# A change to a kernel

A Trainium2 kernel in Tile for eight cores. Each change is traced through the code before it is run; then its result is given, and at the end why.

## The inputs

From the reference program:

~~~python
D_MODEL = 1024
BATCH = 1
SEQ = 512
DEPTH = 2
CHUNK = 64
N_MIXERS = 2
EPS = 1e-6
A_HEADS = 16
A_HEAD_DIM = 64
A_KV_HEADS = 2
A_GROUP = A_HEADS // A_KV_HEADS
A_WINDOW = 128
A_WINDOW_CHUNKS = A_WINDOW // CHUNK
ROPE_THETA = 500000.0
ROPE_DIM = A_HEAD_DIM // 4
A_Q_COLS = A_HEADS * A_HEAD_DIM
A_KV_COLS = A_KV_HEADS * A_HEAD_DIM
A_IN_COLS = A_Q_COLS + 2 * A_KV_COLS
R_HEADS = 4
R_QK_DIM = D_MODEL // R_HEADS
R_V_DIM = 2 * D_MODEL // R_HEADS
R_ROT_BASE = 10000.0
R_QK_COLS = R_HEADS * R_QK_DIM
R_V_COLS = R_HEADS * R_V_DIM
R_IN_COLS = 2 * R_QK_COLS + 2 * R_V_COLS
D_FF = 2816
CONV_WIDTH = 3
N_A_LAYERS = (DEPTH + 1) // 2
N_B_LAYERS = DEPTH // 2
kernel_name = "hybrid_swa_sink_retention_convffn"
_drawn_inputs = setup_float32
def setup_float32(seed: int = 0) -> dict:
    key = jax.random.key(0)
    ks = jax.random.split(key, 14)
    f32 = jnp.float32
    def w(k, shape, fan_in):
        return jax.random.normal(k, shape, f32) * (fan_in ** -0.5)
    return {
        "x": jax.random.normal(ks[0], (BATCH, SEQ, D_MODEL), f32),
        "norm1_g": 1.0 + 0.02 * jax.random.normal(ks[1], (DEPTH, D_MODEL), f32),
        "norm2_g": 1.0 + 0.02 * jax.random.normal(ks[2], (DEPTH, D_MODEL), f32),
        "attn_w_qkv": w(ks[3], (N_A_LAYERS, D_MODEL, A_IN_COLS), D_MODEL),
        "attn_w_o": w(ks[4], (N_A_LAYERS, A_Q_COLS, D_MODEL), A_Q_COLS),
        "attn_q_gain": 1.0 + 0.02 * jax.random.normal(ks[5], (N_A_LAYERS, A_HEAD_DIM), f32),
        "attn_k_gain": 1.0 + 0.02 * jax.random.normal(ks[6], (N_A_LAYERS, A_HEAD_DIM), f32),
        "attn_sinks": 0.5 * jax.random.normal(ks[7], (N_A_LAYERS, A_HEADS), f32),
        "ret_w_in": w(ks[8], (N_B_LAYERS, D_MODEL, R_IN_COLS), D_MODEL),
        "ret_w_o": w(ks[9], (N_B_LAYERS, R_V_COLS, D_MODEL), R_V_COLS),
        "ffn_w_up": w(ks[10], (DEPTH, D_MODEL, 2 * D_FF), D_MODEL),
        "ffn_conv_w": w(ks[11], (DEPTH, CONV_WIDTH, 1, 2 * D_FF), CONV_WIDTH),
        "ffn_conv_b": 0.01 * jax.random.normal(ks[12], (DEPTH, 2 * D_FF), f32),
        "ffn_w_down": w(ks[13], (DEPTH, D_FF, D_MODEL), D_FF),
    }
def setup_float32(seed=0):
    import zlib
    import numpy as np
    out = dict(_drawn_inputs(seed))
    spreads = {}
    factors = {'attn_q_gain': 8.0,
     'attn_k_gain': 8.0,
     'attn_sinks': 8.0,
     'ffn_conv_b': 4.667,
     'norm2_g': 2.923}
    for name, (base, spread) in spreads.items():
        noise = np.random.default_rng([zlib.crc32(name.encode()), seed]).standard_normal(out[name].shape)
        drawn = base * np.exp(spread * noise) if base else spread * noise
        out[name] = __import__('jax').numpy.asarray(drawn.astype(out[name].dtype))
    for name, factor in factors.items():
        out[name] = (out[name] * factor).astype(out[name].dtype)
    return out
def setup_inputs():
    return {k: jnp.asarray(v).astype(jnp.bfloat16) for k, v in setup_float32(0).items()}
~~~

## The kernel

This version passes the check below.

~~~python
import math
import numpy as np
import concourse.bass as bass
from concourse import mybir
BF = mybir.dt.bfloat16
F32 = mybir.dt.float32
F16 = mybir.dt.float16
ALU = mybir.AluOpType
AF = mybir.ActivationFunctionType
AX = mybir.AxisListType
P = 128
T = 512
D = 1024
NH = 2
TH = T // NH
KT = D // P
EPS = 1e-6
C = 8
FF = 2816
FS = FF // C
MP = [128, 128, 96]
SL = [8, 8, 6]
ALL = ("core_a", "core_b", "hbm")
def input_shard_spec():
    return {
        "attn_w_o": (None, None, ALL),
        "ret_w_o": (None, None, ALL),
        "ffn_w_down": (None, None, ALL),
    }
def _host_tables():
    import ml_dtypes
    f = np.float32
    bf = ml_dtypes.bfloat16
    pos = np.arange(T, dtype=f)
    inv = np.power(f(500000.0), -np.arange(8, dtype=f) * f(2.0) / f(16.0)).astype(f)
    ang = pos[:, None] * inv[None, :]
    ca, sa = np.cos(ang).astype(f), np.sin(ang).astype(f)
    arot = np.concatenate([ca, ca, -sa, sa], axis=1)
    arot = arot.reshape(4, P, 32).transpose(1, 0, 2).reshape(P, 128)
    inv = np.power(f(10000.0), -np.arange(128, dtype=f) * f(2.0) / f(256.0)).astype(f)
    ang = inv[:, None] * pos[None, :]
    rc, rs = np.cos(ang), np.sin(ang)
    ident = np.eye(P, dtype=f)
    pairs = np.zeros((P, 4), f)
    for r in range(C):
        pairs[r, r // 2] = 1
    cb = np.concatenate([ident, np.ones((P, P), f), pairs], axis=1).astype(bf)
    rr = np.concatenate([rc, rs], axis=1).astype(bf)
    lg = np.log1p(-np.power(f(2.0), f(-5.0) - np.arange(4, dtype=f))).astype(f)
    s = np.arange(P)[:, None]
    t = np.arange(T)[None, :]
    ok = (s // 64) <= (t // 64)
    dec = np.where(ok[None], np.exp(lg[:, None, None] * np.abs(t - s)[None].astype(f)), 0.0) / 16.0
    cb = np.concatenate([np.ascontiguousarray(cb).view(f), arot.astype(f)], axis=1)
    return cb, rr, dec.astype(f)
def kernel(tc, ins, outs):
    nc = tc.nc
    out = outs[0]
    x = ins["x"]
    cb_np, rr_np, dec_np = _host_tables()
    cb_d = nc.inline_tensor(cb_np, name="cb_tab")
    rr_d = nc.inline_tensor(rr_np, name="rr_tab")
    dec_d = nc.inline_tensor(dec_np, name="dec_tab")
    sp, ac = nc.sync, nc.scalar
    V, A, PE, G = nc.vector, nc.scalar, nc.tensor, nc.gpsimd
    pid_s = sp.partition_id()
    pid_a = ac.partition_id()
    from contextlib import ExitStack
    es = ExitStack()
    with es:
        ET = mybir.EngineType
        es.enter_context(tc.manual_schedule(engines={ET.PE, ET.DVE, ET.Activation, ET.Pool}))
        cp = es.enter_context(tc.sbuf_pool(name="cp", bufs=1))
        wk = es.enter_context(tc.sbuf_pool(name="wk", bufs=2))
        early_cm = tc.sbuf_pool(name="early", bufs=1)
        ea = early_cm.__enter__()
        pm = es.enter_context(tc.psum_pool(name="pm", bufs=5))
        pst = es.enter_context(tc.psum_pool(name="pst", bufs=2))
        pw = es.enter_context(tc.psum_pool(name="pw", bufs=1))
        def ct(name, shape, dt=BF, tag=None):
            return cp.tile(shape, dt, name=name, tag=tag or name)
        def et(name, shape, dt=BF, bufs=2):
            return ea.tile(shape, dt, name=name, tag=name, bufs=bufs)
        def mm(o, l, r, st, sp_):
            PE.matmul(o, l, r, start=st, stop=sp_)
        wz = ct("wz", [P, 512])
        V.memset(wz[:], 0.0)
        wps = pw.tile([P, 512], F32, name="warm")
        def warm(n, w=512):
            ps = wps
            for _ in range(n):
                mm(ps[:, 0:w], wz[:, 0:P], wz[:, 0:w], True, True)
        xt = [et(f"xt{i}", [P, D], bufs=1) for i in range(4)]
        wq = et("wq", [P, KT, 256], bufs=1)
        wo = ct("wo", [P, KT, P])
        cbf = ct("cb", [P, 258], F32)
        cb = cbf[:, 0:130].bitcast(BF)
        rr = ct("rr", [P, 2, T])
        dec = ct("dec", [P, T], F32)
        xown = ct("xown", [P, 4, P])
        wup = [[ct(f"wup0{ab}", [P, KT, FS]) for ab in range(2)], None]
        wdn = [ct("wdn0", [P, 22, P]), None]
        wri = [ct(f"wri{n}", [P, KT, 256]) for n in range(4)]
        wro = ct("wro", [P, 16, P])
        grow = ct("grow", [10, P])
        grow2 = ct("grow2", [3, P])
        crow = ct("crow", [16, FS])
        gcol = ct("gcol", [P, 2], F32)
        grot = ct("grot", [P, 2, 32], F32)
        arg = ct("arg", [P, 4, 2, 32], F32)
        sk = ct("sk", [P, 2])
        ident = cb[:, 0:128]
        ones = cb[:, 128:256]
        pairs = cb[0:8, 256:260]
        arot = cbf[:, 130:258].rearrange("p (t c) -> p t c", c=32)
        sp.dma_start(out=cbf[:], in_=cb_d[:, :])
        sp.dma_start(out=grow[0:8, :], in_=ins["norm1_g"][0, :].rearrange("(k c) -> k c", c=P))
        for i in range(2):
            sp.dma_start(out=xt[i][:], in_=x[0, i * P:(i + 1) * P, :])
        wqd = ins["attn_w_qkv"]
        kv_a = pid_a // 4
        ac.dma_start(out=wq[:, :, 0:128], in_=wqd[0, :, bass.ds(pid_a * 128, 128)].rearrange("(k p) c -> p k c", p=P))
        ac.dma_start(out=wq[:, :, 128:192], in_=wqd[0, :, bass.ds(kv_a * 64 + 1024, 64)].rearrange("(k p) c -> p k c", p=P))
        sp.dma_start(out=wq[:, :, 192:256], in_=wqd[0, :, bass.ds((pid_s // 4) * 64 + 1152, 64)].rearrange("(k p) c -> p k c", p=P))
        sp.dma_start(out=xt[2][:], in_=x[0, 2 * P:3 * P, :])
        for a, nm_ in enumerate(("attn_q_gain", "attn_k_gain")):
            sp.dma_start(out=grow[8 + a:9 + a, :].rearrange("o (e d) -> o e d", e=2),
                         in_=ins[nm_][0:1, :].unsqueeze(1).broadcast_to([1, 2, 64]))
        sp.dma_start(out=xt[3][:], in_=x[0, 3 * P:4 * P, :])
        sp.dma_start(out=sk[:], in_=ins["attn_sinks"][0:1, bass.ds(pid_s * 2, 2)].broadcast_to([P, 2]))
        for ab in range(2):
            c_ = bass.ds(pid_s * FS + ab * FF, FS)
            sp.dma_start(out=crow[ab * 6:ab * 6 + 6, :], in_=ins["ffn_conv_w"][:, :, 0, c_].rearrange("l t c -> (l t) c"))
            sp.dma_start(out=crow[12 + ab * 2:14 + ab * 2, :], in_=ins["ffn_conv_b"][:, c_])
        sp.dma_start(out=grow2[0:2, :], in_=ins["norm2_g"][0:2, bass.ds(pid_s * 128, 128)])
        sp.dma_start(out=grow2[2:3, :], in_=ins["norm1_g"][1:2, bass.ds(pid_s * 128, 128)])
        sp.dma_start(out=wo[:], in_=ins["attn_w_o"][0].rearrange("(p k) c -> p k c", p=P))
        sp.dma_start(out=xown[:], in_=x[0, :, bass.ds(pid_s * 128, 128)].rearrange("(t p) c -> p t c", p=P))
        def load_up(l):
            for ab in range(2):
                sp.dma_start(out=wup[l][ab][:],
                             in_=ins["ffn_w_up"][l, :, bass.ds(pid_s * FS + ab * FF, FS)].rearrange("(k p) c -> p k c", p=P))
        def load_down(l):
            src = ins["ffn_w_down"][l].rearrange("(r q) c -> r q c", r=C)
            for j in range(3):
                sp.dma_start(out=wdn[l][:, 8 * j:8 * j + SL[j], :],
                             in_=src[:, j * P:j * P + MP[j], :].rearrange("r (p a) c -> r p a c", p=16))
        wrd = ins["ret_w_in"]
        hd_s = pid_s // 2
        def gate(dst, src):
            G.tensor_copy(dst, src)
        def load_ri(n, src=None):
            if src is not None:
                gate(wri[n][0:1, 0, 0:1], src)
            off = [hd_s * 256, hd_s * 256 + 1024, pid_s * 256 + 2048, pid_s * 256 + 4096][n]
            sp.dma_start(out=wri[n][:], in_=wrd[0, :, bass.ds(off, 256)].rearrange("(k p) c -> p k c", p=P))
        def load_rd(src):
            gate(rr[0:1, 0, 0:1], src)
            gate(dec[0:1, 0:1], src)
            sp.dma_start(out=rr[:], in_=rr_d[:, :].rearrange("p (a t) -> p a t", a=2))
            sp.dma_start(out=dec[:], in_=dec_d[bass.ds(hd_s, 1), :, :].rearrange("o p t -> (o p) t"))
        def load_ro(src):
            gate(wro[0:1, 0, 0:1], src)
            sp.dma_start(out=wro[:], in_=ins["ret_w_o"][0].rearrange("(k p) c -> p k c", p=P))
        load_up(0)
        load_ri(1)
        load_ri(0)
        load_down(0)
        warm(11)
        tg = pm.tile([P, 16], BF, name="mm")
        PE.transpose(tg[:, 0:8], grow[0:8, :], ident[0:8, 0:8])
        gc1 = ct("gc1", [P, 8], F32)
        V.tensor_copy(gc1[:], tg[:, 0:8])
        nsk = ct("nsk", [P, 2], F32)
        skf = ct("skf", [P, 2], F32)
        mhalf = ct("mhalf", [P, 3], F32)
        V.memset(mhalf[:], -0.5)
        mexp = ct("mexp", [P, 2, 2], F32)
        V.memset(mexp[:, 0, :], -0.5)
        V.memset(mexp[:, 1, :], -1.0)
        mexp8 = ct("mexp8", [P, 8], F32)
        V.memset(mexp8[:], -0.5)
        epsD = ct("epsD", [P, 2], F32)
        V.memset(epsD[:, 0:1], D * EPS)
        V.memset(epsD[:, 1:2], 512 * EPS)
        dg = [ct("dg0", [P, 3, 3, P]), None]
        wqs = et("wqs", [P, KT, 256], F16, bufs=1)
        id16 = ct("id16", [P, P], F16)
        go = ct("go", [P, NH, KT, TH])
        gx = [ct("gx0", [P, NH, C, TH]), ct("gx1", [P, NH, C, TH]), None]
        gst = [ct(f"gst{i}", [C, NH, TH]) for i in range(4)]
        gh = [ct("gh0", [P, NH, 22, TH], tag="gh"), None]
        late = {}
        groups = [list(range(8))]
        cc = None
        sems = []
        def open_cc(shared, n):
            nonlocal cc
            cm = tc.collective(replica_groups=groups, shared_outs=shared, sems=n)
            cc = cm.__enter__()
            sems[:] = list(cc.sems)
            return cm
        cm1 = open_cc([go[:], gx[0][:], gx[1][:], gst[0][:], gst[1][:], gh[0][:]], 16)
        def send(dst, src, pat, **kw):
            s = sems.pop(0)
            inc = cc.remote_dma_broadcast_einops(dst, src, remote_sem=s, repeat=pat, **kw)
            return s, inc, dst
        def recv(tok):
            s, inc, dst = tok
            cc.wait_inc(s, inc, acquire=[dst])
        xT = et("xT", [P, KT, T], bufs=1)
        qkT = et("qkT", [P, 2, T], F16, bufs=1)
        Vo = et("Vo", [P, 4, 64], bufs=1)
        Ve = et("Ve", [P, 5, 64], bufs=1)
        V.memset(Ve[:, 0, :], 0.0)
        x1 = ct("x1", [P, T], F32, tag="x1")
        x2 = ct("x2", [P, T], F32)
        x3b = ct("x3b", [P, T])
        u = [ct("u0", [P, 6, T + 2], tag="u"), None]
        V.memset(u[0][:, :, 0:2], 0.0)
        kr = ct("kr", [P, 2, T])
        vr = ct("vr", [P, 4, 256])
        g32 = ct("g32", [P, 3], F32)
        cw = ct("cw", [P, 3, 16], F32)
        ss = et("ss", [P, 4], F32, 1)
        rsv = et("rsv", [P, 4], F32, 1)
        sqs = [et(f"sq{i}", [P, 3, 65], F32, 1) for i in range(4)]
        r3s = [et(f"r3{i}", [P, 3], F32, 1) for i in range(4)]
        qbs = [et("qb", [P, 2, 4, 64], F16) for _ in range(2)]
        pqs, trs = {}, {}
        def x_sq(tt):
            junk = et("junk", [P, D], BF, 1)
            A.activation(junk[:], xt[tt][:], AF.Square, accum_out=ss[:, tt:tt + 1])
        def x_tr(tt):
            tr = pm.tile([P, KT, P], BF, name="mm")
            for k in range(KT):
                PE.transpose(tr[:, k, :], xt[tt][:, k * P:(k + 1) * P], ident)
            trs[tt] = tr
        def x_ev(tt, eng):
            (A.copy if eng is A else V.tensor_copy)(xT[:, :, tt * P:(tt + 1) * P], trs[tt][:])
        def x_st(tt):
            G.tensor_scalar(sqs[tt][:, :, 64:65], ss[:, tt:tt + 1].unsqueeze(1).broadcast_to([P, 3, 1]), 64 * EPS / D, 64 * EPS * EPS, ALU.mult, ALU.add)
        def x_rs(tt):
            G.tensor_scalar(rsv[:, tt:tt + 1], ss[:, tt:tt + 1], 1.0 / D, EPS, ALU.mult, ALU.add)
            G.tensor_tensor(rsv[:, tt:tt + 1], rsv[:, tt:tt + 1], mhalf[:, 0:1], ALU.pow)
        def at_qkv(tt):
            pq = pm.tile([P, 256], F32, name="mm")
            for k in range(KT):
                mm(pq[:], xT[:, k, tt * P:(tt + 1) * P], wqs[:, k, :], k == 0, k == KT - 1)
            pqs[tt] = pq
        def n_sq(tt):
            A.activation(sqs[tt][:, :, 0:64], pqs[tt][:, 0:192].rearrange("p (a d) -> p a d", d=64), AF.Square)
        def n_v(tt):
            A.mul(Vo[:, tt, :], pqs[tt][:, 192:256], rsv[:, tt:tt + 1])
        def n_ve(tt):
            G.tensor_copy(Ve[0:64, tt, :], Vo[0:64, tt, :])
            G.tensor_copy(Ve[64:128, tt + 1, :], Vo[64:128, tt, :])
        def n_red(tt):
            V.tensor_reduce(r3s[tt][:], sqs[tt][:], AX.X, ALU.add)
            G.tensor_tensor(r3s[tt][:], r3s[tt][:], mhalf[:], ALU.pow)
        rts = {}
        def n_qb(tt):
            h, i = tt // 2, tt % 2
            pq, qb, r3 = pqs[tt], qbs[h], r3s[tt]
            V.tensor_tensor(qb[:, i, 0:2, :], pq[:, 0:128].rearrange("p (a d) -> p a d", d=64),
                            r3[:, 0:2].unsqueeze(2).broadcast_to([P, 2, 64]), ALU.mult)
            V.tensor_scalar(qb[:, i, 2:4, :], pq[:, 128:192].unsqueeze(1).broadcast_to([P, 2, 64]), r3[:, 2:3], None, ALU.mult)
        def n_t(tt):
            h, i = tt // 2, tt % 2
            qb = qbs[h]
            t1 = et("t1", [P, 4, 16], F32)
            t2 = et("t2", [P, 4, 16], F32)
            q4 = qb[:, i, :, :].rearrange("p (a e) d -> p a e d", e=2)
            ar = lambda c, n: arg[:, tt, :, c:c + n].unsqueeze(2).broadcast_to([P, 2, 2, n])
            v4 = lambda t, c, n: t[:, :, c:c + n].rearrange("p (a e) d -> p a e d", e=2)
            V.tensor_tensor(v4(t1, 0, 16), q4[:, :, :, 0:16], ar(0, 16), ALU.mult)
            V.tensor_tensor(v4(t2, 0, 8), q4[:, :, :, 8:16], ar(16, 8), ALU.mult)
            V.tensor_tensor(v4(t2, 8, 8), q4[:, :, :, 0:8], ar(24, 8), ALU.mult)
            rts[tt] = (t1, t2)
        def n_add(tt):
            t1, t2 = rts[tt]
            V.tensor_tensor(qbs[tt // 2][:, tt % 2, :, 0:16], t1[:], t2[:], ALU.add)
        def s_tr(h):
            qb = qbs[h]
            trs2 = [pm.tile([P, 2, P], F16, name="mm") for _ in range(2)]
            for i in range(2):
                for a in range(2):
                    PE.transpose(trs2[a][:, i, :], qb[:, i, 2 * a:2 * a + 2, :].rearrange("p a d -> p (a d)"), id16[:])
            sl = slice(h * TH, (h + 1) * TH)
            V.tensor_scalar(qkT[:, 1, sl], trs2[1][:].rearrange("p i t -> p (i t)"), gcol[:, 1:2], None, ALU.mult)
            A.activation(qkT[:, 0, sl], trs2[0][:].rearrange("p i t -> p (i t)"), AF.Copy, scale=gcol[:, 0:1])
        sst = [dict(mx=et("mx", [P, 2, 2], F32), nm=et("nm", [P, 2, 2], F32), sm=et("sm", [P, 2, 2], F32),
                    ex=et("ex", [P, 2, 2], F32), p=et("p", [P, 2, 2, P], BF), sc=[]) for _ in range(2)]
        def s_mm(h):
            for hd in range(2):
                s_ = pm.tile([P, 2, P], F32, name="mm")
                sst[h]["sc"].append(s_)
                q0, k0 = qkT[hd * 64:hd * 64 + 64, 0, :], qkT[hd * 64:hd * 64 + 64, 1, :]
                if h == 0:
                    V.memset(s_[0:64, 0, 64:128], -1e30)
                for i in range(2):
                    t0 = (2 * h + i) * P
                    mm(s_[64:128, i, :], q0[:, t0 + 64:t0 + 128], k0[:, t0:t0 + 128], True, True)
                    mm(s_[0:64, i, 0:64], q0[:, t0:t0 + 64], k0[:, t0:t0 + 64], True, True)
                    if t0:
                        mm(s_[0:64, i, 64:128], q0[:, t0:t0 + 64], k0[:, t0 - 64:t0], True, True)
        def s_max(h):
            t = sst[h]
            for hd in range(2):
                V.tensor_reduce(t["mx"][:, hd, :], t["sc"][hd][:], AX.X, ALU.max)
                V.tensor_scalar(t["nm"][:, hd, :], t["mx"][:, hd, :], -8.0, nsk[:, hd:hd + 1], ALU.mult, ALU.min)
        def s_exp(h, hd):
            t = sst[h]
            for i in range(2):
                A.activation(t["p"][:, hd, i, :], t["sc"][hd][:, i, :], AF.Exp, bias=t["nm"][:, hd, i:i + 1], scale=8.0,
                             accum_out=t["sm"][:, hd, i:i + 1])
            A.activation(t["ex"][:, hd, :], t["nm"][:, hd, :], AF.Exp, bias=skf[:, hd:hd + 1])
        def s_nrm(h):
            t = sst[h]
            V.tensor_tensor(t["sm"][:], t["sm"][:], t["ex"][:], ALU.add)
            t["ri"] = et("ri", [P, 2, 2], BF)
            with nc.allow_low_precision("softmax weights are bf16"):
                V.reciprocal(t["ri"][:], t["sm"][:])
        def s_spr(h):
            t = sst[h]
            R = pst.tile([P, 2, P], F32, name="st")
            for hd in range(2):
                for i in range(2):
                    mm(R[hd * 64:hd * 64 + 64, i, :], t["ri"][:, hd, i:i + 1].broadcast_to([P, 64]), ident, True, True)
            t["R"] = et("R", [P, 2, P], F32)
            A.copy(t["R"][:], R[:])
        def o_tr(h, hd):
            p_ = sst[h]["p"]
            if hd == 0:
                sst[h]["pT"] = et("pT", [P, 2, 2, P], BF)
            tr = pm.tile([P, 2, P], BF, name="mm")
            for i in range(2):
                PE.transpose(tr[:, i, :], p_[:, hd, i, :], ident)
            V.tensor_copy(sst[h]["pT"][:, hd, :, :], tr[:])
        def o_pv(h):
            pT = sst[h]["pT"]
            po = pm.tile([P, 2, P], F32, name="mm")
            for hd in range(2):
                o = po[hd * 64:hd * 64 + 64, :, :]
                for i in range(2):
                    tt = 2 * h + i
                    mm(o[:, i, 64:128], Vo[:, tt, :], pT[:, hd, i, 64:128], True, True)
                    mm(o[:, i, 0:64], Ve[:, tt, :], pT[:, hd, i, 0:64], True, True)
            sst[h]["po"] = po
        def o_send(h):
            oT = wk.tile([P, TH], BF, name="oT")
            V.tensor_tensor(oT[:], sst[h]["po"][:].rearrange("p i t -> p (i t)"), sst[h]["R"][:].rearrange("p i t -> p (i t)"), ALU.mult)
            return send(go[:, h, :, :], oT[:], "R (p a) f -> S (R p) a f", sizes={"p": 16})
        xg_t = {}
        def out_mm(h, tok):
            recv(tok)
            ps = pm.tile([P, TH], F32, name="mm")
            for i in range(2):
                tt = 2 * h + i
                mm(ps[:, i * P:(i + 1) * P], xown[:, tt, :], ident, i == 0, False)
            for k in range(KT):
                mm(ps[:], wo[:, k, :], go[:, h, k, :], False, k == KT - 1)
            return ps
        def xu_pay(h, ps, xprev, xn, gi):
            sl = slice(h * TH, (h + 1) * TH)
            pay = wk.tile([P, TH], BF, name="pay")
            sq = wk.tile([P, TH], BF, name="sqx")
            if xprev is None:
                V.tensor_scalar(pay[:], ps[:], g32[:, gi:gi + 1], None, ALU.mult)
                A.activation(sq[:], ps[:], AF.Square)
                V.tensor_copy(xn[:, sl], ps[:])
            else:
                V.scalar_tensor_tensor(pay[:], ps[:], g32[:, gi:gi + 1], xg_t[h][:], ALU.mult, ALU.add)
                V.tensor_tensor(xn[:, sl], ps[:], xprev[:, sl], ALU.add)
                A.activation(sq[:], xn[:, sl], AF.Square)
            return send(gx[gi][:, h, :, :], pay[:], "R p f -> S p R f"), sq
        def xu_st(h, xn, sq, sti, gnext=None):
            sl = slice(h * TH, (h + 1) * TH)
            st = pst.tile([P, TH], F32, name="st")
            mm(st[0:1, :], ones[:, 0:1], sq[:], True, True)
            pay2 = wk.tile([1, TH], BF, name="pay2")
            A.copy(pay2[:], st[0:1, :])
            tok = send(gst[sti][:, h, :], pay2[:], "R p f -> S (R p) f")
            if gnext is not None:
                xg_t[h] = wk.tile([P, TH], F32, name="xg")
                A.mul(xg_t[h][:], xn[:, sl], g32[:, gnext:gnext + 1])
            return tok, pay2
        def rs_a(h, tok, sti, sq=False):
            if tok is not None:
                recv(tok)
            st = pst.tile([P, 2], F32, name="st")
            for i in range(2):
                mm(st[:, i:i + 1], gst[sti][:, h, i * P:(i + 1) * P], ones[0:8, 0:1], True, True)
            n = 2 if sq else 1
            xe = wk.tile([P, 2], F32, name="xe")
            A.activation(xe[:], st[:], AF.Identity, bias=epsD[:, 0:1])
            rb = wk.tile([P, n, 2], BF, name=f"rb{n}")
            G.tensor_tensor(rb[:], xe[:].unsqueeze(1).broadcast_to([P, n, 2]), mexp[:, 0:n, :], ALU.pow)
            return rb
        def rs_b(rb, n):
            bc = pst.tile([P, n, TH], F32, name="st")
            for a in range(n):
                for i in range(2):
                    mm(bc[:, a, i * P:(i + 1) * P], rb[:, a, i:i + 1].broadcast_to([P, P]), ident, True, True)
            r = wk.tile([P, n, TH], F32, name=f"rstd{n}")
            A.copy(r[:], bc[:])
            return r
        class Up:
            def __init__(self, l, h, gi, fast=(), nota=()):
                self.l, self.h, self.gi, self.fast, self.nota = l, h, gi, fast, nota
                self.b, self.cb, self.ta, self.ga, self.toks = {}, {}, {}, {}, []
                self.o = 2 + h * TH
                self.up = lambda j: u[l][0:MP[j], 2 * j:2 * j + 2, :]
                self.c = lambda j, ab, tap: ccol(l, j, ab, tap)
            def mm(self, j, ab):
                if j in self.fast:
                    self.b[j, ab] = pm.tile([P, TH], F32, name="mm")
                    dst = self.b[j, ab][0:MP[j], :]
                else:
                    if ab == 0:
                        self.b[j] = pm.tile([P, 2, TH], F32, name="mm")
                    dst = self.b[j][0:MP[j], ab, :]
                for k in range(KT):
                    mm(dst, wup[self.l][ab][:, k, j * P:j * P + MP[j]], gx[self.gi][:, self.h, k, :], k == 0, k == KT - 1)
            def ev1(self, j, ab):
                o, mp = self.o, MP[j]
                V.tensor_tensor(self.up(j)[:, ab, o:o + TH], self.b[j, ab][0:mp, :], self.r[0:mp, 0, :], ALU.mult)
            def ev(self, j):
                o, mp = self.o, MP[j]
                V.tensor_tensor(self.up(j)[:, :, o:o + TH], self.b[j][0:mp, :, :], self.r[0:mp, 0, :].unsqueeze(1).broadcast_to([mp, 2, TH]), ALU.mult)
                if j in self.nota:
                    return
                self.ta[j] = wk.tile([P, TH], F32, name="cva")
                A.mul(self.ta[j][0:mp, :], self.up(j)[:, 0, o:o + TH], self.c(j, 0, 2))
            def conv(self, j, ab, dgt):
                mp, o = MP[j], self.o
                ps = pm.tile([P, TH], F32, name="mm")
                for tap in range(3):
                    mm(ps[0:mp, :], dgt[0:mp, tap, 0:mp], self.up(j)[:, ab, o - 2 + tap:o - 2 + tap + TH], tap == 0, tap == 2)
                return ps
            def cbm(self, j):
                self.cb[j] = self.conv(j, 1, dg[self.l][:, j, :, :])
            def cam(self, j, dgt):
                self.ta[j] = self.conv(j, 0, dgt)
            def gelu(self, j):
                mp = MP[j]
                self.ga[j] = wk.tile([P, TH], BF, name="ga")
                A.activation(self.ga[j][0:mp, :], self.ta[j][0:mp, :], AF.Gelu, bias=self.c(j, 0, 3))
            def tap(self, j, eng=None):
                eng = eng or V
                mp, o = MP[j], self.o
                ta = self.ta[j]
                eng.scalar_tensor_tensor(ta[0:mp, :], self.up(j)[:, 0, o - 1:o - 1 + TH], self.c(j, 0, 1), ta[0:mp, :], ALU.mult, ALU.add)
                eng.scalar_tensor_tensor(ta[0:mp, :], self.up(j)[:, 0, o - 2:o - 2 + TH], self.c(j, 0, 0), ta[0:mp, :], ALU.mult, ALU.add)
                self.gelu(j)
            def prod(self, j):
                mp = MP[j]
                hb = wk.tile([P, TH], BF, name=f"hb{j}")
                V.scalar_tensor_tensor(hb[0:mp, :], self.cb[j][0:mp, :], self.c(j, 1, 3), self.ga[j][0:mp, :], ALU.add, ALU.mult)
                self.toks.append(send(gh[self.l][:, self.h, 8 * j:8 * j + SL[j], :], hb[0:mp, :], "R (p a) f -> S (R p) a f", sizes={"p": 16}))
        def ccol(l, j, ab, tap):
            c_ = 12 + ab * 2 + l if tap == 3 else ab * 6 + l * 3 + tap
            return cw[0:MP[j], j, c_:c_ + 1]
        def make_diag(l, js):
            for j in js:
                for tap in range(3):
                    V.tensor_scalar(dg[l][0:MP[j], j, tap, :], ident[0:MP[j], :], ccol(l, j, 1, tap), None, ALU.mult)
        def ffn_up(l, toks, gi, sti, hooks, fast=()):
            hk = lambda n: hooks.get(n, lambda: None)()
            ua, ub = Up(l, 0, gi), Up(l, 1, gi, fast, (1,) if fast else ())
            recv(toks[0][0])
            ua.mm(0, 0)
            rb = rs_a(0, toks[0][1], sti)
            ua.mm(0, 1)
            ua.mm(1, 0)
            ua.r = rs_b(rb, 1)
            ua.ev(0)
            ua.mm(1, 1)
            hk("rst")
            ua.tap(0)
            hk("banks")
            ua.ev(1)
            ua.mm(2, 0)
            hk("scale")
            hk("pay")
            ua.cbm(0)
            ua.prod(0)
            ua.mm(2, 1)
            hk("st")
            ua.tap(1)
            ua.ev(2)
            ua.cbm(1)
            ua.prod(1)
            recv(toks[1][0])
            ub.mm(0, 0)
            rb = rs_a(1, toks[1][1], sti)
            ua.cbm(2)
            ua.tap(2)
            ub.mm(0, 1)
            ua.prod(2)
            ub.r = rs_b(rb, 1)
            ub.ev(0)
            ub.mm(1, 0)
            ub.mm(1, 1)
            ub.tap(0)
            ub.ev(1)
            ub.mm(2, 0)
            ub.cbm(0)
            ub.prod(0)
            return ua, ub
        def down_mm(l, h, ps, j, tok):
            recv(tok)
            for k in range(8 * j, 8 * j + SL[j]):
                mm(ps[:], wdn[l][:, k, :], gh[l][:, h, k, :], k == 0, k == 21)
        class Ret:
            def __init__(self, h):
                self.h = h
                self.sl = slice(h * TH, (h + 1) * TH)
                self.b = {}
            def proj(self, n, ms=(0, 1)):
                h = self.h
                if 0 in ms:
                    self.b[n] = pm.tile([P, 2, TH], F32, name="mm")
                for m in ms:
                    for k in range(KT):
                        if n == 2:
                            mm(self.b[n][:, m, :], gx[1][:, h, k, m * P:(m + 1) * P], wri[2][:, k, :], k == 0, k == KT - 1)
                        else:
                            mm(self.b[n][:, m, :], wri[n][:, k, m * P:(m + 1) * P], gx[1][:, h, k, :], k == 0, k == KT - 1)
            def rot(self, n):
                sl = self.sl
                raw = lt("rawqk", [P, 2, TH], BF)
                V.tensor_tensor(raw[:], self.b[n][:], self.r[:, n, :].unsqueeze(1).broadcast_to([P, 2, TH]), ALU.mult)
                co, si = rr[:, 0, sl], rr[:, 1, sl]
                if n == 0:
                    self.qr = lt("qr", [P, 2, TH], BF)
                dst = [self.qr[:, 0, :], self.qr[:, 1, :]] if n == 0 else [kr[:, 0, sl], kr[:, 1, sl]]
                ta = lt("rta", [P, 2, TH], BF)
                tb = lt("rtb", [P, 2, TH], BF)
                V.tensor_tensor(ta[:], raw[:], co.unsqueeze(1).broadcast_to([P, 2, TH]), ALU.mult)
                V.tensor_tensor(tb[:], raw[:], si.unsqueeze(1).broadcast_to([P, 2, TH]), ALU.mult)
                V.tensor_tensor(dst[0], ta[:, 0, :], tb[:, 1, :], ALU.subtract)
                V.tensor_tensor(dst[1], ta[:, 1, :], tb[:, 0, :], ALU.add)
            def vev(self):
                A.copy(vr[:, 2 * self.h:2 * self.h + 2, :], self.b[2][:])
            def gev(self):
                self.gs = lt("gs", [P, 2, TH], F32)
                self.th = lt("th", [P, 2, TH], F32)
                V.tensor_tensor(self.gs[:], self.b[3][:], self.r[:, 0, :].unsqueeze(1).broadcast_to([P, 2, TH]), ALU.mult)
                A.activation(self.th[:], self.gs[:], AF.Tanh, scale=0.5)
            def gate(self):
                V.scalar_tensor_tensor(self.gs[:], self.th[:], 1.0, self.gs[:], ALU.add, ALU.mult)
            def score(self):
                h = self.h
                self.nj = 2 * (h + 1)
                self.sds = []
                for j0 in range(0, self.nj, 2):
                    ps = pm.tile([P, 2, TH], F32, name="mm")
                    los = [max(0, j * P - h * TH) for j in (j0, j0 + 1)]
                    for e in range(2):
                        j, n = j0 + e, TH - los[e]
                        for m in range(2):
                            mm(ps[:, e, 0:n], kr[:, m, j * P:(j + 1) * P], self.qr[:, m, los[e]:TH], m == 0, m == 1)
                    for e in range(2):
                        j, lo, n = j0 + e, los[e], TH - los[e]
                        d0 = h * TH + lo - j * P
                        sd = lt(f"sd{j}", [P, TH], BF)
                        V.tensor_tensor(sd[:, 0:n], ps[:, e, 0:n], dec[:, d0:d0 + n], ALU.mult)
                        self.sds.append((sd, lo, n))
            def pv(self):
                h = self.h
                pay = lt("payr", [P, 2, TH], BF)
                self.sq = lt("sqo", [P, 2, TH], BF)
                bank = pm.tile([P, 2, TH], F32, name="mm")
                for m in range(2):
                    for j in range(self.nj):
                        sd, lo, n = self.sds[j]
                        mm(bank[:, m, lo:TH], vr[:, j, m * P:(m + 1) * P], sd[:, 0:n], j == 0, j == self.nj - 1)
                V.scalar_tensor_tensor(pay[:], self.gs[:], 0.5 * math.sqrt(512.0), bank[:], ALU.mult, ALU.mult)
                A.activation(self.sq[:], bank[:], AF.Square)
                self.tg = send(late["gr"][:, h, :, :, :], pay[:], "R p m f -> S p R m f")
            def stat(self, keep=None):
                st = pst.tile([P, TH], F32, name="st")
                for m in range(2):
                    mm(st[0:1, :], ones[:, 0:1], self.sq[:, m, :], m == 0, m == 1)
                pay2 = wk.tile([1, TH], BF, name="pay2")
                A.copy(pay2[:], st[0:1, :])
                if keep is not None:
                    keep.append(pay2)
                self.ts = send(gst[2][:, self.h, :], pay2[:], "R p f -> S (R p) f")
            def out_st(self):
                h = self.h
                recv(self.ts)
                st = pst.tile([P, 2, 4], F32, name="st")
                for i in range(2):
                    mm(st[:, i, :], gst[2][:, h, i * P:(i + 1) * P], pairs, True, True)
                xe = wk.tile([P, 8], F32, name="xe8")
                A.activation(xe[:], st[:].rearrange("p i a -> p (i a)"), AF.Identity, bias=epsD[:, 1:2])
                self.rt = wk.tile([P, 8], F32, name="rt8")
                G.tensor_tensor(self.rt[:], xe[:], mexp8[:], ALU.pow)
            def out_b(self, i):
                h = self.h
                if i == 0:
                    recv(self.tg)
                    self.banks = []
                bank = pm.tile([P, 4, P], F32, name="mm")
                self.banks.append(bank)
                for a in range(4):
                    for k in range(4):
                        kk = 4 * a + k
                        mm(bank[:, a, :], late["gr"][:, h, kk // 2, kk % 2, i * P:(i + 1) * P], wro[:, kk, :], k == 0, k == 3)
            def out_s(self):
                self.rs = []
                for i in range(2):
                    sc = lt(f"rsc{i}", [P, 4, P], BF)
                    V.tensor_tensor(sc[:], self.banks[i][:], self.rt[:, 4 * i:4 * i + 4].unsqueeze(2).broadcast_to([P, 4, P]), ALU.mult)
                    self.rs.append(sc)
            def out_a(self):
                ps = pm.tile([P, TH], F32, name="mm")
                for i in range(2):
                    for a in range(4):
                        mm(ps[:, i * P:(i + 1) * P], self.rs[i][:, a, :], ident, a == 0, a == 3)
                return ps
        def fin_mm(h, pss, j, toks):
            recv(toks[j])
            for i in range(2):
                for k in range(8 * j, 8 * j + SL[j]):
                    mm(pss[i][:], gh[1][:, h, k, i * P:(i + 1) * P], wdn[1][:, k, :], False, k == 21)
        def fin_res(h):
            pss = [pm.tile([P, P], F32, name="mm") for _ in range(2)]
            for i in range(2):
                tt = 2 * h + i
                mm(pss[i][:], x3b[:, tt * P:(tt + 1) * P], ident, True, False)
            return pss
        def fin_out(h, pss):
            for i in range(2):
                tt = 2 * h + i
                fo = wk.tile([P, P], BF, name=f"fo{h}")
                V.tensor_copy(fo[:], pss[i][:])
                tok = send(late["gf"][:, tt, :, :], fo[:], "R p f -> S p R f")
                recv(tok)
                sp.dma_start(out=out[0, tt * P:(tt + 1) * P, :], in_=late["gf"][:, tt, :, :].rearrange("p r f -> p (r f)"))
        H2 = range(NH)
        V.tensor_copy(id16[:], ident)
        x_sq(0)
        x_tr(0)
        x_ev(0, V)
        x_sq(1)
        x_tr(1)
        x_ev(1, V)
        x_st(0)
        x_rs(0)
        x_st(1)
        x_rs(1)
        for k in range(KT):
            if k < 6:
                V.tensor_scalar(wqs[:, k, :], wq[:, k, :], gc1[:, k:k + 1], None, ALU.mult)
            else:
                A.mul(wqs[:, k, :], wq[:, k, :], gc1[:, k:k + 1])
        x_tr(2)
        x_sq(2)
        x_ev(2, V)
        x_st(2)
        at_qkv(0)
        gt_ = pst.tile([P, 2, 16], F32, name="st")
        for a_ in range(2):
            mm(gt_[:, a_, :], ident[0:10, 8 + a_:9 + a_].broadcast_to([10, P]), grow[:, 0:16], True, True)
        for c_, d_, n_ in ((0, 0, 16), (16, 8, 8), (24, 0, 8)):
            V.tensor_copy(grot[:, :, c_:c_ + n_], gt_[:, :, d_:d_ + n_])
        G.tensor_tensor(arg[:], arot.unsqueeze(2).broadcast_to([P, 4, 2, 32]), grot[:].unsqueeze(1).broadcast_to([P, 4, 2, 32]), ALU.mult)
        at_qkv(1)
        n_sq(0)
        n_red(0)
        x_tr(3)
        n_sq(1)
        n_red(1)
        x_sq(3)
        x_ev(3, V)
        tg = pst.tile([P, 16], BF, name="st")
        PE.transpose(tg[:, 0:10], grow[0:10, :], ident[0:10, 0:10])
        x_st(3)
        at_qkv(2)
        at_qkv(3)
        n_qb(0)
        n_v(0)
        V.tensor_copy(gcol[:], tg[:, 8:10])
        n_t(0)
        V.memset(gcol[0:16, :], 1.0)
        V.memset(gcol[64:80, :], 1.0)
        n_sq(2)
        n_qb(1)
        n_v(1)
        n_add(0)
        n_t(1)
        n_red(2)
        n_add(1)
        n_sq(3)
        s_tr(0)
        n_red(3)
        s_mm(0)
        G.tensor_scalar(nsk[:], sk[:], -1.0, None, ALU.mult)
        G.tensor_copy(skf[:], sk[:])
        x_rs(2)
        x_rs(3)
        n_ve(0)
        n_ve(1)
        n_qb(2)
        n_t(2)
        s_max(0)
        s_exp(0, 0)
        s_exp(0, 1)
        n_add(2)
        n_v(2)
        n_qb(3)
        n_t(3)
        n_v(3)
        n_ve(2)
        n_ve(3)
        o_tr(0, 0)
        n_add(3)
        s_nrm(0)
        o_tr(0, 1)
        s_tr(1)
        s_spr(0)
        o_pv(0)
        s_mm(1)
        a = [None, None]
        a[0] = o_send(0)
        s_max(1)
        s_exp(1, 0)
        s_exp(1, 1)
        tg = pst.tile([P, 4], BF, name="st")
        PE.transpose(tg[:, 0:3], grow2[:], ident[0:3, 0:3])
        tg2 = pst.tile([P, 3, 16], BF, name="st")
        for j in range(3):
            PE.transpose(tg2[0:MP[j], j, :], crow[:, j * P:j * P + MP[j]], ident[0:16, 0:16])
        V.tensor_scalar(g32[:, 0:1], tg[:, 0:1], 32.0, None, ALU.mult)
        V.tensor_scalar(g32[:, 1:2], tg[:, 2:3], 32.0, None, ALU.mult)
        V.tensor_scalar(g32[:, 2:3], tg[:, 1:2], 32.0, None, ALU.mult)
        V.tensor_copy(cw[:, 0:2, :], tg2[:, 0:2, :])
        V.tensor_copy(cw[0:96, 2, :], tg2[0:96, 2, :])
        warm(8, 256)
        o_tr(1, 0)
        warm(2, 256)
        o_tr(1, 1)
        s_nrm(1)
        warm(2, 256)
        s_spr(1)
        o_pv(1)
        a[1] = o_send(1)
        A.activation(skf[0:1, 0:1], mhalf[0:1, 0:1], AF.Gelu)
        early_cm.__exit__(None, None, None)
        la = es.enter_context(tc.sbuf_pool(name="late", bufs=1))
        def lt(name, shape, dt=BF, bufs=2):
            return la.tile(shape, dt, name=name, tag=name, bufs=bufs)
        wup[1] = [lt(f"wup1{ab}", [P, KT, FS], bufs=1) for ab in range(2)]
        wdn[1] = lt("wdn1", [P, 22, P], bufs=1)
        dg[1] = lt("dg1", [P, 3, 3, P], bufs=1)
        dga = lt("dga", [P, 2, 3, P], bufs=1)
        b = [[None, None], [None, None]]
        ps = out_mm(0, a[0])
        b[0][0], sq = xu_pay(0, ps, None, x1, 0)
        b[0][1], _ = xu_st(0, x1, sq, 0, 1)
        make_diag(0, [0, 1])
        ps = out_mm(1, a[1])
        b[1][0], sq = xu_pay(1, ps, None, x1, 0)
        b[1][1], p2 = xu_st(1, x1, sq, 0, 1)
        make_diag(0, [2])
        make_diag(1, [0, 1, 2])
        load_rd(p2[0:1, 0:1])
        load_ri(2, p2[0:1, 0:1])
        load_ri(3, p2[0:1, 0:1])
        for t_ in wup[1]:
            gate(t_[0:1, 0, 0:1], p2[0:1, 0:1])
        load_up(1)
        ua, ub = ffn_up(0, b, 0, 0, {})
        ub.mm(2, 1)
        ub.tap(1)
        ub.ev(2)
        ub.cbm(1)
        ub.tap(2)
        ub.prod(1)
        psa = pm.tile([P, TH], F32, name="mm")
        down_mm(0, 0, psa, 0, ua.toks[0])
        ub.cbm(2)
        for j in range(1, 3):
            down_mm(0, 0, psa, j, ua.toks[j])
        d = [[None, None], [None, None]]
        d[0][0], sq = xu_pay(0, psa, x1, x2, 1)
        ub.prod(2)
        psb = pm.tile([P, TH], F32, name="mm")
        down_mm(0, 1, psb, 0, ub.toks[0])
        d[0][1], _ = xu_st(0, x2, sq, 1, 2)
        down_mm(0, 1, psb, 1, ub.toks[1])
        e0, e1 = Ret(0), Ret(1)
        recv(d[0][0])
        e0.proj(1)
        rb = rs_a(0, d[0][1], 1, True)
        down_mm(0, 1, psb, 2, ub.toks[2])
        d[1][0], sq = xu_pay(1, psb, x1, x2, 1)
        e0.proj(0, (0,))
        e0.r = rs_b(rb, 2)
        e0.rot(1)
        e0.proj(0, (1,))
        d[1][1], p2 = xu_st(1, x2, sq, 1, 2)
        e0.rot(0)
        load_ro(p2[0:1, 0:1])
        e0.proj(3)
        e0.gev()
        e0.proj(2, (0,))
        recv(d[1][0])
        recv(d[1][1])
        cm1.__exit__(None, None, None)
        late["gr"] = ct("gr", [P, NH, C, 2, TH])
        late["gf"] = ct("gf", [P, 4, C, P], tag="go")
        gx[2] = ct("gx2", [P, NH, C, TH], tag="gx0")
        gh[1] = ct("gh1", [P, NH, 22, TH], tag="gh")
        late["x3"] = ct("x3", [P, T], F32, tag="x1")
        u[1] = ct("u1", [P, 6, T + 2], tag="u")
        G.memset(u[1][:, :, 0:2], 0.0)
        cm2 = open_cc([late["gr"][:], late["gf"][:], gx[2][:], gst[2][:], gst[3][:], gh[1][:]], 18)
        es.callback(lambda: cm2.__exit__(None, None, None))
        e0.score()
        e0.gate()
        e0.proj(2, (1,))
        e0.vev()
        e1.proj(1, (0,))
        e0.pv()
        e1.proj(1, (1,))
        rb = rs_a(1, None, 1, True)
        for j in (1, 2):
            for tap in range(3):
                V.tensor_scalar(dga[0:MP[j], j - 1, tap, :], ident[0:MP[j], :], ccol(1, j, 0, tap), None, ALU.mult)
        e1.proj(0)
        e0.stat(src := [])
        for j in range(3):
            gate(wdn[1][0:1, 8 * j, 0:1], src[0][0:1, 0:1])
        load_down(1)
        e1.r = rs_b(rb, 2)
        e1.rot(1)
        e1.rot(0)
        e1.proj(3)
        e0.out_st()
        e0.out_b(0)
        e0.out_b(1)
        e0.out_s()
        e1.gev()
        e1.proj(2, (0,))
        ps = e0.out_a()
        g = [[None, None], [None, None]]
        g[0][0], sq = xu_pay(0, ps, x2, late["x3"], 2)
        e1.gate()
        e1.score()
        e1.proj(2, (1,))
        e1.vev()
        g[0][1], _ = xu_st(0, late["x3"], sq, 3)
        e1.pv()
        e1.stat()
        A.copy(x3b[:, 0:TH], late["x3"][:, 0:TH])
        def h_banks():
            e1.out_b(0)
            e1.out_b(1)
        def h_pay():
            ps = e1.out_a()
            g[1][0], h_pay.sq = xu_pay(1, ps, x2, late["x3"], 2)
        def h_st():
            g[1][1], _ = xu_st(1, late["x3"], h_pay.sq, 3)
            A.copy(x3b[:, TH:T], late["x3"][:, TH:T])
        ua, ub = ffn_up(1, g, 2, 3, {"rst": e1.out_st, "banks": h_banks, "scale": e1.out_s, "pay": h_pay, "st": h_st}, (2,))
        ub.ev1(2, 0)
        ub.cam(1, dga[:, 0, :, :])
        ub.gelu(1)
        ub.cbm(1)
        ub.mm(2, 1)
        ub.prod(1)
        ub.ev1(2, 1)
        ub.cam(2, dga[:, 1, :, :])
        ub.gelu(2)
        ub.cbm(2)
        ub.prod(2)
        pa = fin_res(0)
        for j in range(3):
            fin_mm(0, pa, j, ua.toks)
        fin_out(0, pa)
        pb = fin_res(1)
        for j in range(3):
            fin_mm(1, pb, j, ub.toks)
        fin_out(1, pb)
~~~

## The check

Each version is built for the chip and then run in the instruction-level simulator with its race detector on. The run must end, and the outputs must be finite and agree with the reference within bounds. A version can fail by a data race, a semaphore race, a deadlock, NaN or inf, wrong values, a read of memory that it has not written, or a refusal by the build. The simulator fills memory that was never written with NaN and refuses most reads of bytes that still belong to an earlier tile. Tile gives a tile its slot at its first write; tiles of one tag take their slots in the order in which the code first writes them, while other ready work may be reordered; a deadlock over slots is found when the kernel is built.

## Change 1, to the kernel above

~~~diff
--- before.py
+++ after.py
@@ -432,6 +432,9 @@
                     return
                 self.ta[j] = wk.tile([P, TH], F32, name="cva")
                 A.mul(self.ta[j][0:mp, :], self.up(j)[:, 0, o:o + TH], self.c(j, 0, 2))
+            def ta1(self, j):
+                self.ta[j] = wk.tile([P, TH], F32, name="cva")
+                A.mul(self.ta[j][0:MP[j], :], self.up(j)[:, 0, self.o:self.o + TH], self.c(j, 0, 2))
             def conv(self, j, ab, dgt):
                 mp, o = MP[j], self.o
                 ps = pm.tile([P, TH], F32, name="mm")
@@ -467,9 +470,10 @@
                     V.tensor_scalar(dg[l][0:MP[j], j, tap, :], ident[0:MP[j], :], ccol(l, j, 1, tap), None, ALU.mult)
         def ffn_up(l, toks, gi, sti, hooks, fast=()):
             hk = lambda n: hooks.get(n, lambda: None)()
-            ua, ub = Up(l, 0, gi), Up(l, 1, gi, fast, (1,) if fast else ())
+            ua, ub = Up(l, 0, gi), Up(l, 1, gi, fast)
             recv(toks[0][0])
             ua.mm(0, 0)
+            hk("first")
             rb = rs_a(0, toks[0][1], sti)
             ua.mm(0, 1)
             ua.mm(1, 0)
@@ -621,9 +625,9 @@
                     for a in range(4):
                         mm(ps[:, i * P:(i + 1) * P], self.rs[i][:, a, :], ident, a == 0, a == 3)
                 return ps
-        def fin_mm(h, pss, j, toks):
+        def fin_mm(h, pss, j, toks, iis=(0, 1)):
             recv(toks[j])
-            for i in range(2):
+            for i in iis:
                 for k in range(8 * j, 8 * j + SL[j]):
                     mm(pss[i][:], gh[1][:, h, k, i * P:(i + 1) * P], wdn[1][:, k, :], False, k == 21)
         def fin_res(h):
@@ -632,8 +636,8 @@
                 tt = 2 * h + i
                 mm(pss[i][:], x3b[:, tt * P:(tt + 1) * P], ident, True, False)
             return pss
-        def fin_out(h, pss):
-            for i in range(2):
+        def fin_out(h, pss, iis=(0, 1)):
+            for i in iis:
                 tt = 2 * h + i
                 fo = wk.tile([P, P], BF, name=f"fo{h}")
                 V.tensor_copy(fo[:], pss[i][:])
@@ -756,7 +760,6 @@
         wup[1] = [lt(f"wup1{ab}", [P, KT, FS], bufs=1) for ab in range(2)]
         wdn[1] = lt("wdn1", [P, 22, P], bufs=1)
         dg[1] = lt("dg1", [P, 3, 3, P], bufs=1)
-        dga = lt("dga", [P, 2, 3, P], bufs=1)
         b = [[None, None], [None, None]]
         ps = out_mm(0, a[0])
         b[0][0], sq = xu_pay(0, ps, None, x1, 0)
@@ -828,9 +831,6 @@
         e0.pv()
         e1.proj(1, (1,))
         rb = rs_a(1, None, 1, True)
-        for j in (1, 2):
-            for tap in range(3):
-                V.tensor_scalar(dga[0:MP[j], j - 1, tap, :], ident[0:MP[j], :], ccol(1, j, 0, tap), None, ALU.mult)
         e1.proj(0)
         e0.stat(src := [])
         for j in range(3):
@@ -855,7 +855,6 @@
         e1.vev()
         g[0][1], _ = xu_st(0, late["x3"], sq, 3)
         e1.pv()
-        e1.stat()
         A.copy(x3b[:, 0:TH], late["x3"][:, 0:TH])
         def h_banks():
             e1.out_b(0)
@@ -866,22 +865,24 @@
         def h_st():
             g[1][1], _ = xu_st(1, late["x3"], h_pay.sq, 3)
             A.copy(x3b[:, TH:T], late["x3"][:, TH:T])
-        ua, ub = ffn_up(1, g, 2, 3, {"rst": e1.out_st, "banks": h_banks, "scale": e1.out_s, "pay": h_pay, "st": h_st}, (2,))
+        ua, ub = ffn_up(1, g, 2, 3, {"first": e1.stat, "rst": e1.out_st, "banks": h_banks, "scale": e1.out_s, "pay": h_pay, "st": h_st}, (2,))
+        ub.tap(1)
         ub.ev1(2, 0)
-        ub.cam(1, dga[:, 0, :, :])
-        ub.gelu(1)
+        ub.ta1(2)
         ub.cbm(1)
+        pa = fin_res(0)
+        fin_mm(0, pa, 0, ua.toks)
         ub.mm(2, 1)
         ub.prod(1)
+        ub.tap(2)
         ub.ev1(2, 1)
-        ub.cam(2, dga[:, 1, :, :])
-        ub.gelu(2)
+        fin_mm(0, pa, 1, ua.toks)
+        fin_mm(0, pa, 2, ua.toks, (0,))
+        fin_out(0, pa, (0,))
         ub.cbm(2)
         ub.prod(2)
-        pa = fin_res(0)
-        for j in range(3):
-            fin_mm(0, pa, j, ua.toks)
-        fin_out(0, pa)
+        fin_mm(0, pa, 2, ua.toks, (1,))
+        fin_out(0, pa, (1,))
         pb = fin_res(1)
         for j in range(3):
             fin_mm(1, pb, j, ub.toks)
~~~

### Trace

1. The hunks in order.
 - `ta1` is added to `Up`: one "cva" tile from `wk` and one ScalarE multiply of `u`.
 - In `ffn_up`, `ub` loses `nota=(1,)`, so `ub.ev(1)` also makes a "cva" tile. A hook "first" follows `ua.mm(0, 0)`.
 - `fin_mm` and `fin_out` gain `iis`. `recv(toks[j])` stays at the top of `fin_mm`, outside the `iis` loop.
 - `dga` and its six-instruction fill go.
 - `e1.stat()` moves into hook "first" (tags "st", "pay2", and `gst[2]` with one semaphore).
 - The tail: `ub.tap(1)`, `ub.ta1(2)` and `ub.tap(2)` replace `cam`/`gelu`. `fin_res(0)` moves up, and `fin_mm(0, pa, 2, ...)` is called twice, with `(0,)` and `(1,)`.

2. Does anything still read `dga`? Its readers were the two `ub.cam` calls, and both are deleted. `cam` remains defined but uncalled. SBUF use falls. This closes.

3. Does each new tap have a written `ta`? For j=1, `self.nota` is now `()`, so `ub.ev(1)` passes `if j in self.nota` and runs `A.mul(self.ta[j]...)` before `ub.tap(1)`. For j=2, `ub.ev1(2, 0)` writes `up(2)[:, 0, 258:514]`, and `ta1(2)` reads exactly that range on 96 partitions. `tap(2)` then reads columns 257:513 and 256:512. Columns 256 and 257 were written by `ua.ev(2)`, whose o=2 run covers 2:258. All rows are 0:96. Closed by `ub.ev1(2, 0)` standing before `ub.ta1(2)`.

4. Are the operands legal? `ta1` is ScalarE reading bf16 SBUF with a [96, 1] fp32 scale and writing fp32 SBUF. `tap` is VectorE with two SBUF tensors starting at partition 0, so the quadrants agree. Both closed.

5. Can "cva" or "ga" (two slots each) lock? The late cva order is ua2, ub0, ub1, ub2. ub1 needs ua2, whose last reader is the gelu inside `ua.tap(2)`, earlier in the code. ub2 needs ub0, finished by `ub.tap(0)`. The ga order is ua2, ub0, ub1, ub2. ub1 needs `ua.prod(2)` and ub2 needs `ub.prod(0)`, both earlier. No slot waits on later code.

6. Does "mm" with five banks lock? From `ub.mm(2, 0)` the tiles are F20, D0 (`cbm(0)`), D1 (`cbm(1)`), E0 and E1 (`fin_res(0)`), F21 (`mm(2, 1)`), D2 (`cbm(2)`), then two for `fin_res(1)`. Taken as a ring from slot 0, they fall on 0, 1, 2, 3, 4, 0, 1, 2, 3. F21 needs F20, read by `ev1(2, 0)`. D2 needs D0, read by `prod(0)`. The first `pb` tile needs D1, read by `prod(1)`; the second needs E0, read by `fin_out(0, pa, (0,))`. Every release precedes its reuse. At F21 the live set is D1, E0, E1, F21: four. Closed.

7. Does interleaving break the `pa` accumulations? E0 and E1 occupy separate banks, as PSUM tiles are padded to one bank. Each receives one start matmul from `fin_res`, then 8 + 8 + 6 matmuls. The conv matmuls between them go to other banks. The Trainium skill on PSUM clears bits only over the bank written, so E0 and E1 keep theirs. E0 ends at k=21 before `fin_out(0, pa, (0,))` reads it, and E1 likewise in the last call. Values hold.

8. Is the moved `e1.stat` safe? `e1.pv()` writes `self.sq` before `ffn_up` starts, and `self.ts` is set in "first" before "rst" calls `e1.out_st`, which receives it. Pops stay in one order on all cores: `stat` after `xu_st(0, ...)` and before the first product. PE now waits for `g[0][0]` in `ua.mm(0, 0)` ahead of stat, but that payload was sent before and does not depend on the stat. "st" order is stat, rs_a, rs_b, out_st; each is copied out by ScalarE, and stat's copy comes before `rs_a`'s activation. "first" does nothing for layer 0, whose hooks are `{}`. Closed.

9. Semaphores of the second collective number 18. Sends are tg 2, ts 2, g payloads 2, g statistics 2, products 6, final outputs 4, which sums to 18. `sems.pop(0)` never runs dry, and in this collective each semaphore carries exactly one send's `inc`.

10. How many waits take each token? In the passing code, `fin_mm` runs once per (h, j), so `ua.toks[2]` is received once. Now:
 `fin_mm(0, pa, 2, ua.toks, (0,))` runs `recv(toks[2])`, and
 `fin_mm(0, pa, 2, ua.toks, (1,))` runs `recv(toks[2])` again.
 Both reach `cc.wait_inc(s, inc, acquire=[dst])` with the same `s` and `inc`. Does the second wait have an increment to meet? The only send on that `s` in the second collective is `ua.prod(2)`'s: one broadcast from each core, together giving `inc`. `s` was popped from `sems`, so no later send raises it.

11. The body of `wait_inc` is left out. Two readings exist. If it waits for an absolute value of `inc`, the second wait passes at once. If it waits for a further increment of `inc` beyond what earlier waits consumed, as its name and the argument called `inc` suggest, the second waits for 2 × inc while the semaphore stays at inc. That wait never ends.

12. Does other code settle the reading? `rs_a(1, None, 1, True)` skips a receive because `recv(d[1][1])` was already done, but `cm1` has also closed by then, so that is not decisive. A search of the remaining calls finds no other token received twice: among them, `toks[0][0]`, `toks[0][1]`, `self.ts`, `self.tg`, `a[h]` and the `gf` tokens each appear once, and `ub.toks` once per j. The double receive is new with this diff, and no printed line shows it to be harmless.

13. What would hang under the incremental reading? The second wait stands before E1's last six matmuls. `fin_out(0, pa, (1,))`, then `pb` and the last two output blocks, follow. All eight cores reach the same wait, and none has a pending send on `s`. `ub.prod(2)` is on its own semaphore and cannot help.

14. Does the earlier `fin_out(0, pa, (0,))` before `ub.prod(2)` create a cycle between cores? Its `recv(tok)` needs each core's own send of `fo`, which precedes the wait in every core's code and needs only `ua.toks[0..2]`, all from `ua` products issued earlier. Whichever engine holds that wait, no core needs `ub.prod(2)` from another in order to reach it. Closed.

15. Weighing. Slots, first writes, PSUM groups, operand rules, the moved stat and the semaphore count all close. The only open place is the second `recv(toks[2])` in the split `fin_mm`: one send, two `wait_inc` calls on one semaphore. If waits count increments, the result is a certain hang on every schedule. If they compare absolute values, the kernel passes. The call's name and the `inc` argument favour counting, so the forecast is a deadlock, with a real chance of a pass because the deciding body is not printed.

Verdict before the run: it deadlocks (chance of passing: 36 in 100).

### Result

The version deadlocked.

~~~text
concourse.bass_interp.DeadlockException: Deadlock detected!
 Core 1 deadlocked waiting for Sem97 (barrier_Pool_Activation_PE_DVE_SP_release), sem=0 is_ge 1 in instruction I-2959
 Core 1 deadlocked waiting for Sem111 (collective_10_88), sem=32 is_ge 48 in instruction I-3122
~~~

## Trying a fix

Steps 10 and 11 found it: `fin_mm(0, pa, 2, ua.toks, (1,))` announces the token of `ua.prod(2)` a second time. Sem111 rests at 32 while 48 is asked, likely one announcement of 16 without a send. The repair must announce each token once.

~~~diff
--- before.py
+++ after.py
@@ -627,5 +627,6 @@
                 return ps
         def fin_mm(h, pss, j, toks, iis=(0, 1)):
-            recv(toks[j])
+            if 0 in iis:
+                recv(toks[j])
             for i in iis:
                 for k in range(8 * j, 8 * j + SL[j]):
~~~

Every token that `fin_mm` receives is now announced once, in the call whose `iis` holds 0. That call precedes the `(1,)` call, and its acquire covers the whole destination, so the later E1 matmuls stay ordered behind the arrival. Sends still number 18, and no tile or bank is added. The remaining risk is a race or slot fault in the interleaved tail that the deadlock hid; the trace closes those places, so a pass is likely. Chance of passing: 90 in 100.

The patched version passed the check.

The pass confirms that one announcement per token ends the deadlock, and that the interleaved tail hid no second fault from the check; the patched version was not run on a chip. It does not confirm the split into steps of 16, which the try rested on left-out lines as likely. The patch cures the fault and gives up no part of the change. The `recv` could instead move out of `fin_mm` to its callers.

## Why change 1 failed

The rule is that `cc.wait_inc` executes nothing by default: it declares that the semaphore will gain `inc`, gains add up, and later accesses of `dst` wait for the sum. It comes from the collective's interface, not from a printed body. Before the change, one `fin_mm` call per `h` and `j` kept each token to one `recv`.

A chip would probably hang too, since the same wait has no increment to meet (not run).

The trace in hindsight. The forecast was right. Steps 10 and 11 decided it. Step 11 rested on a left-out body, and the result settles its doubt: gains add up.

Step 11's "waits for 2 × inc while the semaphore stays at inc" does not fit the message's numbers: 48 against 32 is a shortfall of 16, whereas twice 32 would be 64. With inc = 16, an earlier 16 likely stood there.

Step 14's "Whichever engine holds that wait" wrongly presumes that an engine does: by default `wait_inc` holds no engine; later accesses of the acquired buffer wait. Its conclusion stands. Likewise step 13's wait falls on E1's last six matmuls, which read the acquired slice of `gh[1]`.

To carry over. When a helper that receives a token is split into several calls, count `recv` calls against sends per token: each `wait_inc` announces a further gain, so a repeated one needs a second send.
